# A change to a kernel

A Trainium2 kernel in raw Bass. Each change is traced through the code before it is run; then its result is given, and at the end why.

## The inputs

From the reference program:

~~~python
D_MODEL = 1024
BATCH = 1
SEQ = 512
DEPTH = 1
CHUNK = 64
HEAD_DIM = 64
N_HEADS_SB = 4
N_HEADS_CH = 8
CONV_CH = 256
CONV_WIDTH = 3
N_PREV_CHUNKS = 8
BAND = (N_PREV_CHUNKS + 1) * CHUNK
REL_CLIP = 128
Q_BLOCK = 128
D_SB = N_HEADS_SB * HEAD_DIM
D_CH = N_HEADS_CH * HEAD_DIM
D_MIX = D_SB + D_CH + CONV_CH
D_IN = 3 * D_SB + 3 * D_CH + 3 * CONV_CH
N_OUT_GROUPS = D_MIX // HEAD_DIM
D_FF = ((8 * D_MODEL // 3 + 255) // 256) * 256
EPS = 1e-6
CONV_CH_2 = D_MODEL
CONV_WIDTH_2 = 31
N_Q_HEADS = 16
N_KV_HEADS = 2
GROUP = N_Q_HEADS // N_KV_HEADS
ATTN_W = N_Q_HEADS * HEAD_DIM
KV_W = N_KV_HEADS * HEAD_DIM
WINDOW = 128
BLOCK = 128
ROPE_THETA = 10000.0
PEER_HEADS = 8
N_KEYS = 128
N_EXPERTS = N_KEYS * N_KEYS
PEER_DKEY = 256
PEER_DHALF = PEER_DKEY // 2
PEER_TOPK = 16
PEER_CHUNK = 128
IN_COLS = 2 * CONV_CH_2 + ATTN_W + 2 * KV_W + 2 * D_MODEL
NEG = -1e30
_drawn_inputs = setup_inputs
def setup_inputs(seed=0):
    out = dict(first_inputs(seed))
    for name, value in second_inputs(seed + 1).items():
        if name != "x":
            out[name + "_2"] = value
    return out
def setup_inputs(seed=0):
    import zlib
    import numpy as np
    out = dict(_drawn_inputs(seed))
    spreads = {}
    factors = {'q_norm_w': 4.404,
     'k_norm_w': 5.506,
     'out_norm_w': 3.567,
     'ffn_norm_w': 4.873,
     'norm1_g_2': 8.0,
     'b_in_2': 8.0,
     'conv_b_2': 64.0,
     'conv_ln_g_2': 64.0,
     'conv_ln_b_2': 64.0,
     'attn_sinks_2': 200.0,
     'norm2_g_2': 64.0,
     'final_g_2': 23.037}
    for name, (base, spread) in spreads.items():
        noise = np.random.default_rng([zlib.crc32(name.encode()), seed]).standard_normal(out[name].shape)
        drawn = base * np.exp(spread * noise) if base else spread * noise
        out[name] = __import__('jax').numpy.asarray(drawn.astype(out[name].dtype))
    for name, factor in factors.items():
        out[name] = (out[name] * factor).astype(out[name].dtype)
    return out
~~~

## The kernel

This version passes the check below. Parts that the changes do not touch are left out, as marked.

~~~python
from contextlib import ExitStack
import concourse.bass as bass
import numpy as np
from concourse import mybir
F32 = mybir.dt.float32
F32R = mybir.dt.float32r
BF16 = mybir.dt.bfloat16
F16 = mybir.dt.float16
I32 = mybir.dt.int32
U32 = mybir.dt.uint32
ALU = mybir.AluOpType
ACT = mybir.ActivationFunctionType
AX_X = mybir.AxisListType.X
P = 128
S = 512
# ... lines 16 to 127 left out
def build(nc, ins, out):
    with ExitStack() as ctx:
# ... lines 130 to 132 left out
        def sem(name):
            if name not in sems:
                sems[name] = ctx.enter_context(nc.semaphore(name))
            return sems[name]
# ... lines 137 to 155 left out
        z1 = esb("z1", [P, Z1_TILES, S], stack=one)
# ... lines 157 to 160 left out
        ab = esb("ab", [P, NT, S], stack=one)
        cvst0 = esb("cvst0", [P, NT, P], stack=one)
        cstat = esb("cstat", [P, 3, 8], stack=one)
        cvst = (cvst0, vst[:, 0, :, :])
        csc = (z1[:, 0:2, :], z1[:, 2:4, :], ab[:, 0:2, :])
# ... lines 166 to 383 left out
        def _(act):
# ... lines 385 to 466 left out
            def sb_logs(n):
                for a in range(NT + 2):
                    if a < NT:
# ... lines 470 to 473 left out
                        act.activation(ab[:, b, 0:w], ps[:, b, 0:w], ACT.Abs).then_inc(sem("sb_abs"), 1)
                    if 0 <= a - 1 < NT:
                        b, w, i = NT - a, a * P, 4 * n + a
                        act.wait_ge(sem("sb_abs"), i)
                        act.activation(ab[:, b, 0:w], ab[:, b, 0:w], ACT.Exp, scale=-1.0).then_inc(sem("sb_e"), 1)
                    if a >= 2:
                        b, w, i = NT + 1 - a, (a - 1) * P, 4 * n + a - 1
                        act.wait_ge(sem("sb_e"), i)
                        act.activation(ab[:, b, 0:w], ab[:, b, 0:w], ACT.Ln, bias=v("one")).then_inc(sem("sb_l"), 1)
            def sb_weights(n):
                for a in range(NT):
                    b, w, i = NT - 1 - a, (a + 1) * P, 4 * n + a + 1
                    act.wait_ge(sem("sb_cum"), i)
                    act.activation(ab[:, b, 0:w], ps[:, b, 0:w], ACT.Exp).then_inc(sem("sb_w0"), 1)
# ... lines 488 to 514 left out
            def weights(n):
                r, w = n % 3, (n % NT + 1) * P
                act.wait_ge(sem("ch_m"), n + 1)
                for e in range(2):
                    act.activation(csc[r][:, e, 0:w], csc[r][:, e, 0:w], ACT.Exp, bias=cstat[:, r, e:e + 1],
                                   accum_out=cstat[:, r, 2 + e:3 + e]).then_inc(sem("ch_e"), 1)
# ... lines 521 to 594 left out
            def exps(n):
# ... lines 596 to 599 left out
                for e in range(2):
                    act.activation(spr[:, n % 2, e, c:], ps[:, 3 + n % 2, 2 * P * e + c:2 * P * e + 2 * P], ACT.Exp,
                                   bias=st[:, 2 + e:3 + e], scale=SCALE, accum_out=st[:, 6 + e:7 + e]
# ... lines 603 to 801 left out
        def _(pe):
# ... lines 803 to 905 left out
            def sb_values(n):
# ... lines 907 to 913 left out
                for b in range(NT):
                    last = nc.tensor.matmul(ps[h, 4, b * P:S], vst[:, p, b, h], ab[:, b, 0:S - b * P],
# ... lines 916 to 942 left out
                    pe.wait_ge(sem("ch_s"), n)
# ... lines 944 to 948 left out
            def turn(n):
# ... lines 950 to 952 left out
                for e in range(2):
                    for b in range(n % NT + 1):
                        last = nc.tensor.transpose(ps[:, 2 + e, b * P:b * P + P], csc[n % 3][:, e, b * P:b * P + P], ident)
# ... lines 956 to 1271 left out
        def _(dve):
# ... lines 1273 to 1304 left out
            def weight_low(g):
                dve.wait_ge(sem("w_hi"), g + 1)
                dve.tensor_tensor(wl[:, g % 2, :], raw[:, g % 2, :], wh[:, g % 2, :].bitcast(F32), ALU.subtract
                                  ).then_inc(sem("w_lo"), 1)
# ... lines 1309 to 1314 left out
            for k in range(KD):
                x_low(0, k)
                if k == 0:
                    first_low(0)
                if k == 2:
                    first_low(1)
            weight_low(1)
            for k in range(KD):
                x_sum(0, k)
            weight_low(2)
            dve.wait_ge(sem("nm_rs"), 1)
            def z1_tile(t):
                tile_done(dve, "in1", t // 2, t % 2)
                z, bank = ORDER1[t], IN1_BANKS[t]
                if z in range(QA, QA + SB_PAIRS):
                    dve.scalar_tensor_tensor(z1[:, z, :], ps[:, bank, :], SCALE, rs, ALU.mult, ALU.mult
                                             ).then_inc(sem("ev_in1"), 1)
                else:
                    dve.tensor_tensor(z1[:, z, :], ps[:, bank, :], rs, ALU.mult).then_inc(sem("ev_in1"), 1)
            for t in range(4):
                z1_tile(t)
            weight_low(3)
            for t in (4, 5):
                z1_tile(t)
            def softplus(n):
                for a in range(NT + 1):
                    if a < NT:
                        b, w, i = NT - 1 - a, (a + 1) * P, NT * n + a + 1
                        dve.wait_ge(sem("sb_l"), i)
                        dve.scalar_tensor_tensor(spl[:, b, 0:w], ps[:, b, 0:w], 0.0, ab[:, b, 0:w], ALU.max, ALU.add
                                                 ).then_inc(sem("sb_sp0"), 1)
                    if a:
                        b, i = NT - a, NT * n + a
                        dve.wait_ge(sem("sb_sp0"), i)
                        dve.tensor_tensor(spl[:, b, 0:P], spl[:, b, 0:P], upper, ALU.mult).then_inc(sem("sb_sp"), 1)
            def masked(n):
                for a in range(NT):
                    b = NT - 1 - a
                    dve.wait_ge(sem("sb_w0"), NT * n + a + 1)
                    dve.scalar_tensor_tensor(ab[:, b, 0:P], ab[:, b, 0:P], 3.0e38, upper, ALU.min, ALU.mult
                                             ).then_inc(sem("sb_w"), 1)
            def head_normed(z):
                m = HEAD_NORMS[z]
                dve.wait_ge(sem("hn_rs"), m + 1)
                dve.scalar_tensor_tensor(z1[:, z, :], z1[:, z, :], v("qn" if z < KB else "kn"), hn[:, m % 2, :], ALU.mult,
                                         ALU.mult).then_inc(sem("hn_ap"), 1)
            def group_normed(j):
                m = GROUP_NORMS[j]
                dve.wait_ge(sem("hn_rs"), m + 1)
                dve.scalar_tensor_tensor(yT[:, j, :], yT[:, j, :], v("out_norm", j), hn[:, m % 2, :], ALU.mult,
                                         ALU.mult).then_inc(sem("hn_ap"), 1)
            softplus(0)
            z1_tile(6)
            masked(0)
            weight_low(4)
            softplus(1)
            z1_tile(7)
            masked(1)
            z1_tile(8)
            weight_low(5)
            softplus(2)
            head_normed(QB)
            z1_tile(9)
            masked(2)
            head_normed(KB)
            z1_tile(10)
            weight_low(6)
            softplus(3)
            z1_tile(11)
            masked(3)
            head_normed(QB + 1)
            z1_tile(12)
            weight_low(7)
            dve.wait_ge(sem("bt_ready"), 1)
            def shifted(n):
                p, i, r = n // NT, n % NT, n % 3
                w = (i + 1) * P
                dve.wait_ge(sem("ch_sc"), n + 1)
                if n >= 3:
                    dve.wait_ge(sem("ch_t"), n - 2)
# ... lines 1395 to 1400 stand in the diff
                dve.wait_ge(sem("ch_e"), 2 * n + 2)
                dve.reciprocal(cstat[:, r, 4:6], cstat[:, r, 2:4]).then_inc(sem("ch_r"), 1)
                dve.wait_ge(sem("ch_r"), n + 1)
                for e in range(2):
                    dve.tensor_scalar(csc[r][:, e, 0:w], csc[r][:, e, 0:w], cstat[:, r, 4 + e:5 + e], None, ALU.mult
                                      ).then_inc(sem("ch_p"), 1)
            def conv_part(c, a, b):
                y, hc = yT[:, SB_PAIRS + CH_PAIRS + c, :], z1[:, GC + c, :]
                for op in range(a, b):
                    if op == 0:
                        dve.wait_ge(sem("ev_in1"), done_in1(XC + c))
                        dve.tensor_tensor(hc, hc, z1[:, XC + c, :], ALU.mult).then_inc(sem("cv_1"), 1)
                    elif op == 1:
                        dve.wait_ge(sem("cv_1"), 4 * c + 1)
                        dve.tensor_scalar(y, hc, v("conv", 3 * c + 2), None, ALU.mult).then_inc(sem("cv_1"), 1)
                    elif op < 4:
                        back = op - 1
                        dve.wait_ge(sem("cv_1"), 4 * c + op)
                        dve.scalar_tensor_tensor(y[:, back:S], hc[:, 0:S - back], v("conv", 3 * c + 2 - back), y[:, back:S],
                                                 ALU.mult, ALU.add).then_inc(sem("cv_1"), 1)
                    else:
                        dve.wait_ge(sem("cv_1"), 4 * c + op)
                        dve.tensor_tensor(y, y, z1[:, GB + c, :], ALU.mult).then_inc(sem("cv_y"), 1)
            groups_split = 0
            def group_low(j):
                nonlocal groups_split
                groups_split += 1
                dve.wait_ge(sem("sp_h"), SPLIT["gr"] + groups_split)
                dve.tensor_tensor(gl[:, j, :], yT[:, j, :], gh[:, j, :].bitcast(F32), ALU.subtract).then_inc(sem("sp_l"), 1)
            g = 8
            for n in range(CH_BEATS):
                if 0 <= n - 1 < CH_STEPS:
                    shifted(n - 1)
                if 0 <= n - 2 < CH_STEPS:
                    divided(n - 2)
                if n == 0:
                    head_normed(KB + 1)
                if n - 2 in HEAD_BEAT:
                    head_normed(HEAD_BEAT[n - 2])
                if n - 2 in GROUP_BEAT:
                    group_normed(GROUP_BEAT[n - 2])
                if n:
                    for t in tiles_done_in(n - 1):
                        z1_tile(t)
                if n >= 2 and any(t % 2 for t in tiles_done_in(n - 2)):
                    weight_low(g)
                    g += 1
                if n in CONV_BEAT:
                    conv_part(*CONV_BEAT[n])
                if n in SPLIT_BEAT:
                    if n >= CH_STEPS:
                        dve.wait_ge(sem("cv_y"), 1)
# ... lines 1453 to 1462 stand in the diff
            group_low(7)
            add_to_x("out1", 1)
            dve.wait_ge(sem("nm_rs"), 2)
            with dve.Fori(0, FF_TILES // 2) as i:
                for q in range(2):
                    if q:
                        dve.wait_ge(sem("w_used"), i * 2 + (FIRST["ffn"] + 3))
                    else:
                        dve.wait_ge(sem("half_mm"), i * 2 + (HALVES["ffn"] + 1))
                    dve.wait_ge(sem("ffn_u"), i * 2 + (q + 1))
                    dve.tensor_tensor(sg[:, q, :], ps[:, q, :], rs, ALU.mult).then_inc(sem("ffn_g"), 1)
                for q in range(2):
                    if q:
                        dve.wait_ge(sem("w_used"), i * 2 + (FIRST["ffn"] + 4))
                    else:
                        dve.wait_ge(sem("half_mm"), i * 2 + (HALVES["ffn"] + 2))
                    dve.wait_ge(sem("hid_l"), i * 2 + (q + 1))
                    dve.tensor_tensor(hid[:, q, :], ps[:, 2 + q, :], rs, ALU.mult).then_inc(sem("ffn_um"), 1)
                for q in range(2):
                    dve.wait_ge(sem("ffn_s"), i * 2 + (q + 1))
                    dve.wait_ge(sem("ffn_um"), i * 2 + (q + 3))
                    dve.tensor_tensor(hid[:, q, :], hid[:, q, :], sg[:, q, :], ALU.mult).then_inc(sem("ffn_u"), 1)
            dve.wait_ge(sem("pos_loaded"), 16)
            two_pi = 2.0 * np.pi
            part1 = 6.28125
            part2 = float((np.array([two_pi - part1], np.float32).view(np.uint32) & np.uint32(0xFFFFF000))
                          .view(np.float32)[0])
            part3 = float(np.float32(two_pi - part1 - part2))
            to_whole = 1.5 * 2.0 ** 23
            limit = 3.1415925
            whole, angle = sqb[:, 0, :], sqb[:, 1, :]
            dve.wait_ge(sem("hid_l"), FF_TILES + 2)
            chain(dve.tensor_copy(angle, angles_in))
            chain(dve.tensor_scalar(angle, angle, v("inv"), None, ALU.mult))
            for q, shift in ((0, np.pi / 2), (1, 0.0)):
                a = angles[:, q, :]
                chain(dve.tensor_scalar(whole, angle, 1.0 / two_pi, shift / two_pi, ALU.mult, ALU.add))
                chain(dve.tensor_scalar(whole, whole, to_whole, None, ALU.add))
                chain(dve.tensor_scalar(whole, whole, -to_whole, None, ALU.add))
                chain(dve.scalar_tensor_tensor(a, whole, -part1, angle, ALU.mult, ALU.add))
                chain(dve.scalar_tensor_tensor(a, whole, -part2, a, ALU.mult, ALU.add))
                chain(dve.scalar_tensor_tensor(a, whole, -part3, a, ALU.mult, ALU.add))
                chain(dve.tensor_scalar(a, a, float(shift), limit, ALU.add, ALU.min))
                chain(dve.tensor_scalar(a, a, -limit, None, ALU.max))
            dve.sem_inc(sem("rp_a"), 1)
            for k in range(KD):
                if k < KD - 1:
                    dve.wait_ge(sem("down_sum"), k + 1)
                else:
                    dve.wait_ge(sem("w_used"), FIRST["in2"] + 2)
                dve.tensor_tensor(xT[:, k, :], xT[:, k, :], ps[:, k, :], ALU.add).then_inc(sem("x_tile"), 1)
                if k == 0:
                    dve.wait_ge(sem("w_lo"), FIRST["in2"] + 2)
                    weight_low(FIRST["in2"])
                else:
                    x_low(2, k - 1)
            x_low(2, KD - 1)
            weight_low(FIRST["in2"] + 1)
            for k in range(KD):
                x_sum(2, k)
            dve.tensor_scalar(nsink[:, :], v("sinks", 0, 2 * SWA_PAIRS), -1.0, None, ALU.mult).then_inc(sem("ns"), 1)
            conv_steps = TAPS + 1
            conv_done = 0
            def conv_step(n):
                i, m, q = n // (2 * conv_steps), n // 2 % conv_steps, n % 2
                j = 2 * i + q
                acc, u = u_tile(GATE + j), u_tile(VAL + j)
                if m == 0:
                    if q == 0:
                        dve.wait_ge(sem("ev_in2"), ORDER2.index(GATE + 2 * i + 1) + 1)
                    dve.tensor_tensor(u, u, acc, ALU.mult).then_inc(sem(f"cv2_{q}"), 1)
                    return
                back = m - 1
                w = v("conv2", j * TAPS + (TAPS - 1 - back))
                dve.wait_ge(sem(f"cv2_{q}"), i * TAPS + m)
                if back == 0:
                    dve.tensor_scalar(acc, u, w, v("conv2_b", j), ALU.mult, ALU.add).then_inc(sem(f"cv2_{q}"), 1)
                else:
                    dve.scalar_tensor_tensor(acc[:, back:S], u[:, 0:S - back], w, acc[:, back:S], ALU.mult, ALU.add
                                             ).then_inc(sem("cv2_y" if m == TAPS else f"cv2_{q}"), 1)
# ... lines 1543 to 1604 left out
            for t in range(4, Z2_TILES + 1):
# ... lines 1606 to 1612 left out
                if t % 2 == 0 and t < Z2_TILES:
                    weight_low(g0 + t // 2 + 1)
# ... lines 1615 to 1630 left out
            weight_low(g0 + 1)
# ... lines 1632 to 1635 left out
            weight_low(g0 + 2)
# ... lines 1637 to 1653 left out
            weight_low(g0 + 3)
# ... lines 1655 to 1662 left out
            weight_low(g0 + 4)
            for j in range(KD):
# ... lines 1665 to 1671 left out
                if j == 5:
                    weight_low(g0 + 5)
# ... lines 1674 to 1902 left out
~~~

## The check

Each version is built for the chip and then run in the instruction-level simulator with its race detector on. The run must end, and the outputs must be finite and agree with the reference within bounds. A version can fail by a data race, a semaphore race, a deadlock, NaN or inf, wrong values, a read of memory that it has not written, or a refusal by the build. The simulator fills memory that was never written with NaN and refuses most reads of bytes that still belong to an earlier tile.

## Change 1, to the kernel above

~~~diff
--- before.py
+++ after.py
@@ -1395,6 +1395,9 @@
                 dve.scalar_tensor_tensor(csc[r][:, :, 0:w], ps[:, 0:2, 0:w], SCALE, bt[:, 2 * p:2 * p + 2, (3 - i) * P:S],
                                          ALU.mult, ALU.add).then_inc(sem("ch_s"), 1)
                 dve.wait_ge(sem("ch_s"), n + 1)
+                if n:
+                    dve.wait_ge(sem("ch_q"), n)
+                dve.tensor_scalar(ab[:, 3, 0:w], csc[r][:, 0, 0:w], 1.0, None, ALU.mult, ALU.max, accum_out=cstat[:, r, 6:7]).then_inc(sem("ch_q"), 1)
                 dve.tensor_reduce(cstat[:, r, 0:2], csc[r][:, :, 0:w], AX_X, ALU.max, negate=True).then_inc(sem("ch_m"), 1)
             def divided(n):
                 r, w = n % 3, (n % NT + 1) * P
@@ -1453,10 +1456,10 @@
                     group_low(SPLIT_BEAT[n])
             assert g == FIRST["out1"] + 1
             group_normed(6)
+            weight_low(g)
             group_low(4)
+            group_normed(5)
             group_low(6)
-            weight_low(g)
-            group_normed(5)
             dve.wait_ge(sem("cv_y"), CV_TILES)
             group_low(5)
             group_normed(7)
~~~

### Trace

1. Hunk by hunk.
 - `shifted(n)`: adds a wait on `ch_q` (value n, skipped at n=0) and a VectorE `tensor_scalar` that reads `csc[r][:, 0, 0:w]`, writes `ab[:, 3, 0:w]` and `cstat[:, r, 6:7]`, and increments `ch_q`.
 - Tail: `weight_low(g)` moves ahead of `group_low(4)`, and `group_normed(5)` ahead of `group_low(6)`. Semaphores: `w_hi`, `w_lo`, `sp_h`, `sp_l`, `hn_rs`, `hn_ap`.

2. Can the `ch_q` wait stall? At n=0 there is no wait and the count becomes 1. At n=1 the wait is for 1, at n=7 for 7, and at the last call for that call's n. Each was supplied by the previous call on the same queue. Only this line increments it among the printed lines, once per call, so each wait has one meaning.

3. Is the input ready? The instruction follows `dve.wait_ge(sem("ch_s"), n + 1)`, the wait for the write of `csc[r]` by the preceding `scalar_tensor_tensor`. The DRAIN warning about same-engine read-after-write is thus met by a semaphore. Width matches: `w = (i + 1) * P`, 128 at n=0, 384 at n=2, 512 at n=3; both operands use `0:w`, inside 512.

4. Does the output overlap a live slot? `csc = (z1[:, 0:2, :], z1[:, 2:4, :], ab[:, 0:2, :])`. At n=2 and n=14 r is 2, so the source is row 0 of `ab` and the output row 3. Rows 0 and 1 hold scores; row 3 lies outside every slot. Each call overwrites row 3 after the previous one, and the `ch_q` wait orders that write after write. The result is never read.

5. Who else holds row 3 of `ab`? The earlier phase does: `masked(3)` writes `ab[:, 3, 0:P]` first, at a=0, and TensorE's `sb_values` reads `ab[:, b, 0:S - b * P]`, for b=3 columns 0:128. At n=0 the new write covers exactly 0:128. Is that last read finished? DVE first passes `dve.wait_ge(sem("ch_sc"), n + 1)`, an increment from the TensorE score step. The Trainium skill says matmuls start and complete in program order, so a score step issued after `sb_values(3)` covers its read. The call order on the PE queue is in left-out lines. The scores land in `ps[:, 0:2]`, banks that `sb_weights` still reads for the last head, which is consistent with scores coming after. This stays the main open risk.

6. Can ACT overwrite the source early? `weights(n)` exponentiates `csc[r]` in place after `ch_m >= n + 1`. That increment belongs to the `tensor_reduce` behind the new instruction. VectorE's queue is strict FIFO, so the added read is over when the reduce completes.

7. Do the statistics collide? `cstat` is `[P, 3, 8]`. Columns 0:2 are the negated maxima, 2:4 ACT's sums, 4:6 the reciprocals; column 6 is in bounds and outside all of them. The slot repeats at n+3, and the chain of `ch_q` waits orders that rewrite.

8. Is the instruction legal? It has one SBUF tensor input, an SBUF output, an immediate 1.0 and an accumulator output; `ALU.max` with no second scalar serves as the reduction. The skill knows a `tensor_scalar` form with accumulator output. Finite masked scores times 1.0 stay finite.

9. Tail counts: `group_low` still runs 4, 6, 5, 7, so `groups_split` pairs with the same groups. `group_normed` still runs 6, 5, 7, each using its own m. `weight_low(g)` has g equal to `FIRST["out1"] + 1`, by the assert, and still follows `weight_low(g - 1)`. No increment order within a semaphore changes.

10. Could the moves form a cycle? `weight_low(g)` needs `w_hi >= g + 1`. A cycle would need that split to depend on `group_low(4)`; likewise `hn_rs` for group 5 would have to depend on `group_low(6)`. `group_normed(6)`, which makes group 6 ready to split, remains ahead of both. The buffer `wl[:, g % 2]` last held weight g-2, from before `out1`, so its release precedes the group products. The ACT and PE lines that decide this are left out; nothing printed ties either wait to the delayed instructions.

11. Forecast: a pass. The riskiest access is the first write of `ab[:, 3, 0:128]`, held behind `dve.wait_ge(sem("ch_sc"), n + 1)`. Behind it ranks a possible cycle from the tail moves, with no printed line completing one.

Verdict before the run: it passes the check (chance of passing: 77 in 100).

### Result

The version passed the check.

## Why change 1 passed

A near version failed with a data race:

~~~text
RaceCondition: Single-core race (core 0)
READ(z1) without proper synchronization with prior op WRITE(z1) which is DVE instruction #91, but this READ is only synchronized with DVE instructions through #90.
Prior Instruction I-8343 : DVE TensorScalarPtr wait:S[ch_s]>=1 out=[dt.float32@z1_set:[[12288, 128], [1, 128]], dt.float32@cstat_set+6:[[24, 128], [1, 1]]] in=[dt.float32@z1_set:[[12288, 128], [1, 128]], 1] op0=AluOpType.mult reverse0=False op1=AluOpType.max reverse1=False apply_transpose=False is_tensor_scalar_addr=False is_scalar_tensor_tensor=False is_tensor_tensor_scan=False negate_second_output=False 
[cut]
~~~

From that version to this one:

~~~diff
--- before.py
+++ after.py
@@ -1396,5 +1396,7 @@
                                          ALU.mult, ALU.add).then_inc(sem("ch_s"), 1)
                 dve.wait_ge(sem("ch_s"), n + 1)
-                dve.tensor_scalar(csc[r][:, 0, 0:w], csc[r][:, 0, 0:w], 1.0, None, ALU.mult, ALU.max, accum_out=cstat[:, r, 6:7])
+                if n:
+                    dve.wait_ge(sem("ch_q"), n)
+                dve.tensor_scalar(ab[:, 3, 0:w], csc[r][:, 0, 0:w], 1.0, None, ALU.mult, ALU.max, accum_out=cstat[:, r, 6:7]).then_inc(sem("ch_q"), 1)
                 dve.tensor_reduce(cstat[:, r, 0:2], csc[r][:, :, 0:w], AX_X, ALU.max, negate=True).then_inc(sem("ch_m"), 1)
             def divided(n):
~~~

The riskiest place is the added `tensor_scalar` in `shifted`: it stands between the write of `csc[r]` and the `tensor_reduce` that reads the same bytes. This version sends the scaled copy to `ab[:, 3, 0:w]`, so within `shifted` `csc[r]` keeps its one VectorE writer, the `scalar_tensor_tensor`, covered by `dve.wait_ge(sem("ch_s"), n + 1)`; `divided` writes it again only after `ch_e`. The reduce and ACT's `weights` therefore need nothing new. The copy's own rewrites of `ab[:, 3, ...]` are ordered by `dve.wait_ge(sem("ch_q"), n)`.

The near version wrote `csc[r][:, 0, 0:w]` in place and incremented nothing. Its message names the prior write as a DVE TensorScalarPtr with `z1` as both out and in, DVE instruction #91, and a READ of `z1` synchronized only through #90. The reader is cut off; it is likely the `tensor_reduce` directly behind. The deciding rule, from the message and from the Trainium skill's VectorE page: a same-engine read after write on VectorE, with no explicit drain between, needs a semaphore.

Row 3 of `ab` was also used by `masked(3)` and `sb_values`. `ab` slot 2 covers only `ab[:, 0:2, :]`, and `shifted` first waits on `ch_sc`; the PE order behind that increment is in left-out lines, and the pass shows no conflict in the simulator.

On a chip. No chip run of this version is shown, and a pass in the simulator leaves that open.

The trace in hindsight. The forecast was right. Steps 3, 4 and 6 decide it: the source is complete at `ch_s`, the output lies outside every `csc` slot, and the following reduce reads bytes that the new instruction does not write. The trace did not say outright that an in-place output would have raced with that reduce.

Recounted: widths 128, 384 and 512 at n=0, 2 and 3 hold; r=2 at n=2 and n=14 holds; `ch_q` values 1 and 7 hold.

Steps 5, 9 and 10 leaned partly on left-out lines: the PE call order, and the ACT and PE producers behind the tail moves. The pass settles both for the simulator: no race on row 3 of `ab`, and no cycle from moving `weight_low(g)` and `group_normed(5)`.

To carry over. When an instruction is added between a VectorE write and a VectorE read of the same tile, check whether its output touches those bytes: if it does, the reader needs a wait on the new write or an explicit drain, and if it goes to scratch, the scratch's earlier users and own rewrites need ordering.
